# A change to a kernel

A Trainium2 kernel in raw Bass. Each change is traced through the code before it is run; then its result is given, and at the end why.

## The inputs

From the reference program:

~~~python
D_MODEL = 1024
BATCH = 1
SEQ = 256
DEPTH = 1
N_MEM = 256
ROPE_THETA = 10000.0
EPS = 1e-6
MAX_POS_OFFSET = 4096
NEG = -1e30
FORCE = 1e9
GLA_HEADS = 4
GLA_DK = D_MODEL // 2 // GLA_HEADS
GLA_DV = D_MODEL // GLA_HEADS
GLA_RANK = 16
GLA_TAU = 16.0
GLA_CHUNK = 64
NSA_HEADS = 16
NSA_KV_HEADS = 4
NSA_GROUP = NSA_HEADS // NSA_KV_HEADS
NSA_HD = D_MODEL // NSA_HEADS
CMP_LEN = 32
CMP_STRIDE = 16
CMP_HIDDEN = 256
SLC_BLOCK = 64
SLC_TOPN = 16
WINDOW = 512
NSA_Q_BLOCK = 64
N_NSA_BRANCH = 3
MEM_HEADS = 4
MEM_HD = D_MODEL // MEM_HEADS
N_BRANCH = 3
BRANCH_WIDTH = D_MODEL
SPLITS = (
    GLA_HEADS * GLA_DK,
    GLA_HEADS * GLA_DK,
    GLA_HEADS * GLA_DV,
    GLA_RANK,
    GLA_HEADS * GLA_DV,
    NSA_HEADS * NSA_HD,
    6 * NSA_KV_HEADS * NSA_HD,
    NSA_HEADS * N_NSA_BRANCH,
    NSA_HEADS * NSA_HD,
    MEM_HEADS * MEM_HD,
    MEM_HEADS * MEM_HD,
    N_BRANCH * D_MODEL,
)
D_IN = sum(SPLITS)
kernel_name = "hybrid_gla_nsa_memory_gated_block"
~~~

The reference program's inputs, by name, type and shape:

~~~text
x: float32 [1, 256, 1024]
mem: float32 [1, 256, 1024]
positions: int32 [1, 256]
norm_gain: float32 [1, 1024]
mem_norm_gain: float32 [1, 1024]
w_in: float32 [1, 1024, 11840]
w_gla_alpha: float32 [1, 16, 512]
b_gla_alpha: float32 [1, 512]
gla_out_norm: float32 [1, 256]
nsa_q_norm: float32 [1, 64]
nsa_k_norm: float32 [1, 3, 64]
pe_cmp_k: float32 [1, 32, 64]
pe_cmp_v: float32 [1, 32, 64]
w_cmp_k1: float32 [1, 32, 64, 256]
w_cmp_k2: float32 [1, 256, 64]
w_cmp_v1: float32 [1, 32, 64, 256]
w_cmp_v2: float32 [1, 256, 64]
w_mem_kv: float32 [1, 1024, 2048]
mem_q_norm: float32 [1, 256]
mem_k_norm: float32 [1, 256]
w_branch: float32 [1, 3, 1024, 1024]
w_out: float32 [1, 1024, 1024]
~~~

## The kernel

This version passes the check below. Parts that the changes do not touch are left out, as marked.

~~~python
from contextlib import ExitStack
import numpy as np
import concourse.bass as bass
from concourse import mybir
P = 128
SEQ, D, MEM = 256, 1024, 256
NT = SEQ // P
KB = D // P
NCOL = 512
GH, DK, DV, RANK, TAU, CHUNK = 4, 128, 256, 16, 16.0, 64
NH, NKV, HD = 16, 4, 64
HALF = HD // 2
NCMP, CSTRIDE, CLEN, CHID = 15, 16, 32, 256
NP_ = 16
MH, MHD = 4, 256
EPS, NEG = 1e-6, -1e30
SPLITS = (GH * DK, GH * DK, GH * DV, RANK, GH * DV, NH * HD, 6 * NKV * HD, NH * 3, NH * HD, MH * MHD, MH * MHD, 3 * D)
COL = [sum(SPLITS[:i]) for i in range(len(SPLITS))]
# ... lines 19 to 26 left out
F32, F32R, BF16 = mybir.dt.float32, mybir.dt.float32r, mybir.dt.bfloat16
U8, I32 = mybir.dt.uint8, mybir.dt.int32
ALU = mybir.AluOpType
ACT = mybir.ActivationFunctionType
AX = mybir.AxisListType.X
TABLE_SET = {ACT.Exp: "natural_log_exp_and_others", ACT.Ln: "natural_log_exp_and_others",
             ACT.Silu: "silu_and_others", ACT.Sin: "silu_and_others", ACT.Sigmoid: "sigmoid_and_others",
             ACT.Gelu_apprx_tanh: "gelu_apprx_tanh_and_others"}
JOBS = ["kv0", "kv1", "kv2", "nq0", "nq1", "small", "cmp0", "cmp1", "gq0", "gk0", "gv0", "gv1", "gg0", "gg1",
        "mgb0", "mgb1", "ng0", "ng1", "zb0", "zb1", "mga0", "mga1", "mg0", "mg1", "za0", "za1", "mq0", "mq1",
        "mk0", "mk1", "mv0", "mv1", "mgm0", "mgm1", "zm0", "zm1", "out0", "out1"]
PIECES = {j: 4 for j in JOBS}
PIECES["small"] = 1
PIECES["cmp0"] = PIECES["cmp1"] = 2
TICK_OF = {}
TICKS = []
for _j in JOBS:
    TICK_OF[_j] = len(TICKS)
    TICKS += [(_j, s) for s in range(PIECES[_j])]
NTICK = len(TICKS)
# ... lines 47 to 65 stand in the diff
            at("act", T + t, "kv_square", b, t)
            at("dve", T + t, "kv_rope", b, t)
            at("act", T + t, "kv_rstd", b, t)
            at("pool", T + t, "kv_finish", b, t)
            at("pe", T + t + 1, "k_turn", b, t)
            at("act", T + t + 1, "k_turned", b, t)
    for t in range(NT):
        at("pe", end["kv0"] + 2 + t, "vc_turn", t)
        at("act", end["kv0"] + 2 + t, "vc_turned", t)
    for kind in range(2):
        at("pool", end["kv0"] + 4 + kind, "cmp_blocks", kind)
    for i in range(2):
        T = end[f"nq{i}"]
        for t in range(NT):
            at("act", T, "q_square", i, t)
            at("dve", T, "q_rope", i, t)
            at("pool", T, "q_finish", i, t)
            at("pe", T + t + 1, "q_turn", i, t)
            at("act", T + t + 1, "q_turned", i, t)
    at("act", end["nq1"] + 2, "q_rstd")
    T = end["small"]
    at("act", T, "small_out")
    at("dve", T, "gates")
    for kind in range(2):
        T = end[f"cmp{kind}"]
        at("act", T, "cmp_gelu", kind)
        at("pe", T + 1, "cmp_turn", kind)
        at("dve", T + 1, "cmp_turned", kind)
    T = end["cmp1"] + 1
    at("pe", T + 1, "kc")
    at("dve", T + 1, "kc_out")
    at("pool", T + 1, "vc_spread")
    at("pe", T + 2, "vc")
    at("dve", T + 2, "vc_out")
    for t in range(NT):
        at("pe", T + 2 + t, "cs", t)
        at("dve", T + 2 + t, "cs_max", t)
        at("act", T + 2 + t, "cs_exp", t)
        at("dve", T + 3 + t, "cs_sum", t)
        at("pe", T + 4 + t, "cs_turn", t)
        at("dve", T + 4 + t, "cs_turned", t)
        for u in range(2):
            at("pe", T + 5 + t * 2 + u, "o", 0, t, u)
            at("dve", T + 5 + t * 2 + u, "o_out", 0, t, u)
    T = T + 6
    order = []
    for b in (1, 2):
        for t in range(NT):
            for u in range(2):
                for s in range(2 if t == 0 else 4):
                    order.append((b, t, u, s))
    for n, key in enumerate(order):
        b, t, u, s = key
        at("pe", T + n, "s", *key)
        at("dve", T + n, "s_max", *key)
        at("act", T + n, "s_exp", *key)
        at("pe", T + n + 2, "p_turn", *key)
        at("dve", T + n + 2, "p_turned", *key)
        at("pe", T + n + 3, "pv", *key)
        if s == (1 if t == 0 else 3):
            at("dve", T + n + 4, "o_out", b, t, u)
    nsa_end = T + len(order) + 4
    for lv in range(7):
        at("pool", end["gq0"] + 2 * lv, "level_mask", lv)
    for job in ("gq0", "gk0"):
        at("act", end[job], "gqk_out", job)
    for i in range(2):
        for t in range(NT):
            at("dve", end[f"gv{i}"] + t, "gv_out", i, t)
            at("act", end[f"gg{i}"] + t // 2, "silu", f"gg{i}", t)
            at("pool", end[f"gg{i}"] + 1 + t, "gla_gain", i, t)
    T = end["gg0"]
    for z in range(2):
        at("pe", T + 1 + z, "z", z)
        at("act", T + 1 + z, "z_abs", z)
        at("dve", T + 1 + z, "z_min", z)
    at("act", T + 3, "z_log")
    at("dve", T + 3, "cumsum")
    T = max(nsa_end, end["gg1"]) + 1
    at("act", T, "chunk_exp_q")
# ... lines 146 to 149 left out
    T = T + 2
    for n, lv in enumerate(levels):
        L = T + 2 * n
        if lv not in ("diag", "chunk"):
            at("dve", L - 2, "level_diff", lv)
            if lv != "tiles":
                at("act", L - 2, "level_exp", lv)
                at("dve", L - 1, "level_k", lv)
                at("pool", L - 1, "level_q", lv)
# ... lines 159 to 161 left out
    T = T + 2 * len(levels)
# ... lines 163 to 166 left out
    gla_end = T + 4
    for i in range(2):
        for t in range(NT):
            at("act", end[f"ng{i}"], "silu", f"ng{i}", t)
            at("dve", end[f"ng{i}"], "nsa_gate", i, t)
    for c in ("b", "a", "m"):
        for i in range(2):
            for t in range(NT):
                T = {"b": end[f"ng{i}"] + t, "a": gla_end + 1 + 2 * i + t, "m": end["mv1"] + 5 + 2 * i + t}[c]
                at("pe", T, "y_turn", c, i, t)
                at("act", T, "y_hi", c, i, t)
                at("dve", T, "y_lo", c, i, t)
                at("act", end[f"mg{c}{i}"], "merge", c, i, t)
                at("dve", end[f"z{c}{i}"] + t // 2, "mix", c, i, t)
                if c != "b":
                    at("pool" if c != "m" else "dve", end[f"z{c}{i}"] + t // 2, "mix_add", c, i, t)
    T = end["mg1"] + 4
# ... lines 184 to 188 left out
    T = end["za1"] - 2
# ... lines 190 to 207 left out
    T = end["mv1"]
    for n in range(4):
        key = (n % 2, n // 2)
        at("pe", T + n, "ms", *key)
        at("dve", T + n, "ms_max", *key)
        at("act", T + n, "ms_exp", *key)
        at("pe", T + n + 1, "mp_turn", *key)
        at("dve", T + n + 1, "mp_turned", *key)
        at("pe", T + n + 2, "mo", *key)
        at("dve", T + n + 2, "mo_out", *key)
# ... lines 218 to 225 left out
    return {e: [sorted(tick, key=lambda item: URGENCY.get((e, item[0]), 0)) for tick in ticks]
            for e, ticks in plan.items()}
PLAN = make_plan()
def keys_of(engine, step):
    return [key for tick in PLAN[engine] for s, key in tick if s == step]
class Signal:
    def __init__(self, sem, keys, per=1):
        self.sem, self.per = sem, per
        self.place = {k: n for n, k in enumerate(keys)}
    def of(self, *key, part=None):
        return self.place[key] * self.per + (self.per if part is None else part + 1)
# ... lines 237 to 246 left out
RING_STEPS = ("vec_turn", "xt_turn", "k_turn", "vc_turn", "q_turn", "cmp_turn", "kc", "vc", "cs",
              "cs_turn", "s", "p_turn", "z", "level", "go", "y_turn", "mt_turn", "mq_sum",
              "mk_sum", "ms", "mp_turn", "mo")
def ring_plan():
    uses = [("vec_turn", ())] + [("xt_turn", (g,)) for g in range(4)]
    uses += [(s, k) for tick in PLAN["pe"] for s, k in tick if s in RING_STEPS]
    bank = {use: RING_BANKS[n % len(RING_BANKS)] for n, use in enumerate(uses)}
    before = {use: uses[n - len(RING_BANKS)] if n >= len(RING_BANKS) else None for n, use in enumerate(uses)}
    return bank, before
def layer(nc, x, mem, positions, norm_gain, mem_norm_gain, w_in, w_gla_alpha, b_gla_alpha, gla_out_norm,
# ... lines 257 to 260 left out
    with ctx:
        def sb(name, shape, dt=F32):
            return ctx.enter_context(nc.sbuf_tensor(name, shape, dt))
        def sem(name):
            return ctx.enter_context(nc.semaphore(name))
        raw = sb("raw", [P, RAW_SLOTS, 4, NCOL])
        whi = sb("whi", [P, SPLIT_SLOTS, 2 * NCOL], F32R)
        wlo = sb("wlo", [P, SPLIT_SLOTS, 2 * NCOL], F32R)
# ... lines 269 to 372 left out
        x_in = [sem(f"x_in{t}") for t in range(NT)]
        vec_in, small_in, mem_in = sem("vec_in"), sem("small_in"), sem("mem_in")
        raw_in = [sem(f"raw_in{i}") for i in range(RAW_SLOTS)]
        small_w = sem("small_w")
# ... lines 377 to 387 stand in the diff
        out_units = [k[:3] for tick in PLAN["pe"] for s, k in tick if s == "o" or (s == "pv" and k[3] == 0)]
        k_turn_done = Signal(sem("k_turn_done"), keys_of("pe", "k_turn"))
        vc_turn_done = Signal(sem("vc_turn_done"), keys_of("pe", "vc_turn"))
        q_turn_done = Signal(sem("q_turn_done"), keys_of("pe", "q_turn"))
# ... lines 392 to 410 left out
        kv_square_done = Signal(sem("kv_square_done"), keys_of("act", "kv_square"))
        kv_rstd_done = Signal(sem("kv_rstd_done"), keys_of("act", "kv_rstd"))
        k_turned_done = Signal(sem("k_turned_done"), keys_of("act", "k_turned"))
        vc_turned_done = Signal(sem("vc_turned_done"), keys_of("act", "vc_turned"))
        q_square_done = Signal(sem("q_square_done"), keys_of("act", "q_square"))
        q_turned_done = Signal(sem("q_turned_done"), keys_of("act", "q_turned"))
        q_rstd_done = Signal(sem("q_rstd_done"), keys_of("act", "q_rstd"))
        small_out_done = Signal(sem("small_out_done"), keys_of("act", "small_out"))
        cmp_gelu_done = Signal(sem("cmp_gelu_done"), keys_of("act", "cmp_gelu"))
        cs_exp_done = Signal(sem("cs_exp_done"), keys_of("act", "cs_exp"))
        s_exp_done = Signal(sem("s_exp_done"), keys_of("act", "s_exp"))
# ... lines 422 to 439 left out
        kv_rope_done = Signal(sem("kv_rope_done"), keys_of("dve", "kv_rope"))
        q_rope_done = Signal(sem("q_rope_done"), keys_of("dve", "q_rope"))
        gates_done = Signal(sem("gates_done"), keys_of("dve", "gates"))
        cmp_turned_done = Signal(sem("cmp_turned_done"), keys_of("dve", "cmp_turned"))
        kc_out_done = Signal(sem("kc_out_done"), keys_of("dve", "kc_out"))
        vc_out_done = Signal(sem("vc_out_done"), keys_of("dve", "vc_out"))
        cs_max_done = Signal(sem("cs_max_done"), keys_of("dve", "cs_max"))
        cs_sum_done = Signal(sem("cs_sum_done"), keys_of("dve", "cs_sum"))
        cs_turned_done = Signal(sem("cs_turned_done"), keys_of("dve", "cs_turned"))
        s_max_done = Signal(sem("s_max_done"), keys_of("dve", "s_max"))
        p_turned_done = Signal(sem("p_turned_done"), keys_of("dve", "p_turned"))
        o_out_done = Signal(sem("o_out_done"), keys_of("dve", "o_out"))
# ... lines 452 to 473 left out
        kv_finish_done = Signal(sem("kv_finish_done"), keys_of("pool", "kv_finish"))
        q_finish_done = Signal(sem("q_finish_done"), keys_of("pool", "q_finish"))
        cmp_blocks_done = Signal(sem("cmp_blocks_done"), keys_of("pool", "cmp_blocks"), per=4)
        vc_spread_done = Signal(sem("vc_spread_done"), keys_of("pool", "vc_spread"), per=4)
        gla_gain_done = Signal(sem("gla_gain_done"), keys_of("pool", "gla_gain"))
        level_q_done = Signal(sem("level_q_done"), keys_of("pool", "level_q"))
# ... lines 480 to 484 left out
        kv_sum_done = Signal(sem("kv_sum_done"), keys_of("dve", "kv_rope"))
        q_sum_done = Signal(sem("q_sum_done"), keys_of("dve", "q_rope"))
        x_norm_done = Signal(sem("x_norm_done"), [(0,), (1,)])
        xt_lo_done = Signal(sem("xt_lo_done"), [(g,) for g in range(4)])
# ... lines 489 to 491 left out
        mix_add_pool = Signal(sem("mix_add_pool"), keys_of("pool", "mix_add"))
        mix_add_dve = Signal(sem("mix_add_dve"), keys_of("dve", "mix_add"))
        ring_readers = {
            "vec_turn": vec_turned_done,
            "xt_turn": xt_lo_done,
            "k_turn": k_turned_done,
# ... lines 498 to 517 left out
        def ring(name, *key):
            return ps[:, ring_bank[(name, key)], :]
        def ring_reader(name, *key):
            return ring_readers[ring_before[(name, key)][0]].sem
        def ring_read(name, *key):
            before, its_key = ring_before[(name, key)]
            return ring_readers[before].of(*its_key)
        def job_end(job):
            return piece_done.of(TICK_OF[job] + PIECES[job] - 1)
        def job_bank(job, t):
            return ps[:, (JOBS.index(job) % 2) * 2 + t, :]
        def job_readers(job):
# ... lines 530 to 533 left out
            if job == "small":
# ... lines 535 to 537 left out
            if job in ("gq0", "gk0"):
# ... lines 539 to 541 left out
            if job[:2] in ("gg", "ng") or job in ("mg0", "mg1"):
# ... lines 543 to 555 left out
        for j in JOBS:
            if j == "small":
                loads.append((j, 0, 1))
# ... lines 559 to 562 left out
        load_of = {TICK_OF[j] + s0 + d: n for n, (j, s0, k) in enumerate(loads) for d in range(k)}
        def raw_piece(tick):
            job, s = TICKS[tick]
            slot = load_of[tick] % RAW_SLOTS
            if job == "small":
                return raw[:, slot, 0:2, :].rearrange("p k n -> p (k n)")[:, 0:KB * SMALL]
            return raw[:, slot, 2 * (s % 2):2 * (s % 2) + 2, :].rearrange("p k n -> p (k n)")
        def split_width(tick):
            return KB * SMALL if TICKS[tick][0] == "small" else 2 * NCOL
        def raw_sem(tick):
            return raw_in[load_of[tick] % RAW_SLOTS]
        def raw_value(tick):
            return (load_of[tick] // RAW_SLOTS + 1) * 16
        block = ctx.enter_context(nc.Block())
        @block.sync
        def _(sp):
            for t in range(NT):
                sp.dma_start(xtok[:, t, :], x[0, t * P:(t + 1) * P, :]).then_inc(x_in[t], 16)
            def weights(n):
                job, s0, k = loads[n]
                slot = n % RAW_SLOTS
                if n >= RAW_SLOTS:
                    j0, p0, k0 = loads[n - RAW_SLOTS]
                    for tick in range(TICK_OF[j0] + p0, TICK_OF[j0] + p0 + k0):
                        if is_split(tick):
                            m = order_of[tick]
                            sp.wait_ge(hi_made.sem, hi_made.of(m))
                            sp.wait_ge(lo_made(m).sem, lo_made(m).of(m))
                        else:
                            sp.wait_ge(piece_done.sem, piece_done.of(tick))
                if job == "small":
# ... lines 594 to 613 left out
                else:
                    c0 = {"kv": C_NKV, "nq": C_NQ, "gq": C_GQ, "gk": C_GK, "gv": C_GV, "gg": C_GG, "ng": C_NGATE,
# ... lines 616 to 635 left out
            for kind, w in enumerate((w_cmp_k2, w_cmp_v2)):
                for c in range(2):
                    sp.dma_start(w2[:, kind, :, c, :], w[0].rearrange("(b f) d -> f b d", f=P)).then_inc(small_in, 16)
            for n in range(1, len(loads)):
                if loads[n][0] == "za0" and loads[n][1] == 0:
# ... lines 641 to 655 left out
        def _(pe):
            def turn(bank, sources):
                for n, src in enumerate(sources):
# ... lines 659 to 661 left out
            def piece(tick):
                job, s = TICKS[tick]
                first, last = s == 0, s == PIECES[job] - 1
                if first and JOBS.index(job) >= 2:
                    for reader, key in job_readers(JOBS[JOBS.index(job) - 2]):
                        pe.wait_ge(reader.sem, reader.of(*key))
                if job.startswith("cmp"):
                    kind = int(job[3])
                    pe.wait_ge(raw_sem(tick), raw_value(tick))
                    if first:
                        pe.wait_ge(cmp_blocks_done.sem, cmp_blocks_done.of(kind))
                    w = raw[:, load_of[tick] % RAW_SLOTS, :, :].rearrange("p a n -> p (a n)")
                    for c in range(8):
                        ins = pe.matmul(job_bank(job, 0)[0:60, 0:CHID], blocks[:, kind, 8 * s + c, :],
                                        w[:, c * CHID:(c + 1) * CHID], start=(first and c == 0),
                                        stop=(last and c == 7))
                    ins.then_inc(piece_done.sem, 1)
                    return
                n = order_of[tick]
                pe.wait_ge(hi_made.sem, hi_made.of(n))
                pe.wait_ge(lo_made(n).sem, lo_made(n).of(n))
                slot = n % SPLIT_SLOTS
                kn, width = (KB, SMALL) if job == "small" else (2, NCOL)
                hi = whi[:, slot, 0:kn * width].rearrange("p (k n) -> p k n", k=kn)
                lo = wlo[:, slot, 0:kn * width].rearrange("p (k n) -> p k n", k=kn)
                if job[0] == "z" or job[:2] in ("mk", "mv"):
                    ah, al = yth, ytl
                else:
                    ah, al = xth, xtl
                if s == 0:
                    if job == "mk0":
                        for g in range(4):
                            pe.wait_ge(mt_lo_done.sem, mt_lo_done.of(g))
                    if job == "kv0":
                        pe.wait_ge(xt_lo_done.sem, xt_lo_done.of(3))
                if (job[0] == "z" or job == "out0") and s % 2 == 0:
                    for t in range(NT):
                        pe.wait_ge(y_lo_done.sem, y_lo_done.of(job[1] if job[0] == "z" else "out", s // 2, t))
                for d in range(kn):
                    k = 2 * s + d if job != "small" else d
                    start, stop = k == 0, k == KB - 1
                    if job in CHAN:
# ... lines 704 to 711 left out
                    elif job == "small":
# ... lines 713 to 732 left out
                ins.then_inc(piece_done.sem, 1)
            def k_turn(b, t):
                pe.wait_ge(kv_finish_done.sem, kv_finish_done.of(b, t))
                pe.wait_ge(ring_reader("k_turn", b, t), ring_read("k_turn", b, t))
                turn(ring("k_turn", b, t), [kdup[:,
# ... lines 738 to 748 left out
            def cmp_turn(kind):
                pe.wait_ge(cmp_gelu_done.sem, cmp_gelu_done.of(kind))
                pe.wait_ge(ring_reader("cmp_turn", kind), ring_read("cmp_turn", kind))
                turn(ring("cmp_turn", kind), [hid[:, kind,
# ... lines 753 to 786 left out
            def out_free(b, t, u):
                n = out_units.index((b, t, u))
# ... lines 789 to 796 left out
            def s(b, t, u, q):
# ... lines 798 to 805 left out
                for i, h8 in enumerate(unit_heads(t, q)):
# ... lines 807 to 820 left out
            def pv(b, t, u, q):
# ... lines 822 to 826 left out
                for i, h8 in enumerate(unit_heads(t, q)):
# ... lines 828 to 842 left out
            def level(lv, t):
                if lv == "diag":
                    k, q = kg, qg
                    pe.wait_ge(gqk_out_done.sem, gqk_out_done.of("gk0"))
# ... lines 847 to 943 left out
            steps = {f.__name__: f for f in (k_turn, vc_turn, q_turn, cmp_turn, kc, vc, cs, cs_turn, o, s, p_turn, pv,
# ... lines 945 to 955 left out
            for tick in range(len(PLAN["pe"])):
                if tick < NTICK:
                    piece(tick)
                for name, key in PLAN["pe"][tick]:
                    steps[name](*key)
        def job_pair(job):
            b0 = (JOBS.index(job) % 2) * 2
            return ps[:, b0:b0 + 2, :]
        @block.scalar
        def _(act):
            act_links = Count()
            loaded = [None]
            def f(out_, in_, func, **kw):
                if TABLE_SET.get(func, loaded[0]) != loaded[0]:
                    loaded[0] = TABLE_SET[func]
                    act.preload_act_table_set(loaded[0])
                return act.activation(out_, in_, func, **kw)
            def hi_half(tick):
                n = order_of[tick]
                act.wait_ge(raw_sem(tick), raw_value(tick))
# ... lines 976 to 982 stand in the diff
                act.wait_ge(act_chain, act_links.next())
                return f(out_, out_, ACT.Exp, scale=-0.5, **({"bias": bias} if bias is not None else {}))
            def kv_square(b, t):
                act.wait_ge(piece_done.sem, job_end(f"kv{b}"))
# ... lines 987 to 997 left out
            def kv_rstd(b, t):
                act.wait_ge(kv_sum_done.sem, kv_sum_done.of(b, t))
                rsqrt(rsk[:, b, t, :], ssk[:, b, t, :], HD).then_inc(kv_rstd_done.sem, 1)
            def k_turned(b, t):
                act.wait_ge(k_turn_done.sem, k_turn_done.of(b, t))
                dst = ct[:, 0] if b == 0 else kt[:, b - 1]
                act.copy(dst[:, :, t * P:(t + 1) * P], ring("k_turn", b, t).rearrange("p (g s) -> p g s",
                        g=NKV)).then_inc(k_turned_done.sem, 1)
            def vc_turned(t):
# ... lines 1007 to 1009 left out
            def q_square(i, t):
                act.wait_ge(piece_done.sem, job_end(f"nq{i}"))
# ... lines 1012 to 1016 left out
            def q_turned(i, t):
# ... lines 1018 to 1020 left out
            def q_rstd():
                act.wait_ge(q_sum_done.sem, q_sum_done.of(1, 1))
                rsqrt(rsq[:, :, :], ssq[:, :, :], HD, bias=ln_scale[:, 0:1]).then_inc(q_rstd_done.sem, 1)
            def small_out():
                act.wait_ge(piece_done.sem, job_end("small"))
                act.copy(lrt[:, :], job_bank("small", 0)[0:RANK, 0:SEQ])
                g = job_bank("small", 1)[:, 0:128].rearrange("p (t n) -> p t n", t=NT)[:, :, 0:NH * 3]
                f(gates[:, :, :], g, ACT.Exp, scale=-1.0).then_inc(small_out_done.sem, 1)
            def cmp_gelu(kind):
                act.wait_ge(piece_done.sem, job_end(f"cmp{kind}"))
                f(hid[:, kind, :], job_bank(f"cmp{kind}", 0)[0:60, 0:CHID],
                        ACT.Gelu_apprx_tanh).then_inc(cmp_gelu_done.sem, 1)
            def cs_exp(t):
                act.wait_ge(cs_max_done.sem, cs_max_done.of(t))
                f(csc[:, t, :, :], csc[:, t, :, :], ACT.Exp).then_inc(cs_exp_done.sem, 1)
            def s_exp(b, t, u, q):
# ... lines 1037 to 1044 left out
                for i, h8 in enumerate(unit_heads(t, q)):
# ... lines 1046 to 1050 left out
            def gqk_out(job):
                act.wait_ge(piece_done.sem, job_end(job))
                dst = (qg if job == "gq0" else kg).rearrange("p h s -> p (h s)")
                src = job_pair(job).rearrange("p b n -> p (b n)")
                act.mul(dst, src, DK ** -0.5 if job == "gq0" else 1.0).then_inc(gqk_out_done.sem, 1)
            def silu(job, t):
                act.wait_ge(piece_done.sem, job_end(job))
                i = int(job[2])
                cols = slice(i * NCOL, (i + 1) * NCOL)
                if job[0] == "g":
                    act.wait_ge(piece_done.sem, piece_done.of(TICK_OF["cmp1"] + 1))
# ... lines 1062 to 1110 left out
            def y_hi(c, i, t):
                act.wait_ge(y_turn_done.sem, y_turn_done.of(c, i, t))
                last_user = {"b": None, "a": "zb1", "m": "mv1", "out": "mgm1"}[c]
                if last_user:
                    act.wait_ge(piece_done.sem,
# ... lines 1116 to 1118 left out
            def merge(c, i, t):
                act.wait_ge(piece_done.sem, job_end(f"mg{c}{i}"))
# ... lines 1121 to 1135 left out
            def mt_hi(g):
                act.wait_ge(mt_turn_done.sem, mt_turn_done.of(g))
                act.wait_ge(piece_done.sem, job_end("za1"))
# ... lines 1139 to 1142 left out
            def mq_square(i):
                act.wait_ge(piece_done.sem, job_end(f"mq{i}"))
# ... lines 1145 to 1152 left out
            def mk_square(i):
                act.wait_ge(piece_done.sem, job_end(f"mk{i}"))
# ... lines 1155 to 1161 left out
            def ms_exp(t, hp):
# ... lines 1163 to 1166 left out
                    act.wait_ge(mp_turn_done.sem, n - 1)
                for i in range(2):
                    h = 2 * hp + i
                    ins = f(mprobs[:, n % 2, i * MEM:(i + 1) * MEM], ring("ms", t, hp)[:, i * MEM:(i + 1) * MEM],
                            ACT.Exp, bias=nbias[:, n % 4, i:i + 1], scale=rsmq[:, h, t:t + 1],
# ... lines 1172 to 1178 stand in the diff
            act.preload_act_table_set(loaded[0])
            act.wait_ge(consts, 2)
            for t in range(NT):
                act.wait_ge(x_in[t], 16)
                f(oa[:, t, :], xtok[:, t, :], ACT.Square, accum_out=ssx[:, t:t + 1]).then_inc(act_chain, 1)
                act.wait_ge(act_chain, act_links.next())
            rsqrt(rsx[:, 0:2], ssx[:, 0:2], D).then_inc(x_rstd_done.sem, 1)
            hi_half(0)
            act.wait_ge(vec_turned_done.sem, vec_turned_done.of())
            for g in range(4):
                act.wait_ge(xt_turn_done.sem, xt_turn_done.of(g))
                for k in range(2):
                    ins = f(xth[:, 2 * g + k, :], ring("xt_turn", g)[:, k * SEQ:(k + 1) * SEQ], ACT.Copy,
                            scale=gain[:, 2 * g + k:2 * g + k + 1])
                ins.then_inc(xt_hi_done.sem, 1)
            for tick in range(1, AHEAD):
                hi_half(tick)
            act.wait_ge(angles_done.sem, angles_done.of())
            f(sines, ang[:, 3], ACT.Sin)
            f(ang[:, 2], ang[:, 3], ACT.Abs).then_inc(act_chain, 1)
# ... lines 1199 to 1206 stand in the diff
        def _(dve):
            dve_links = Count()
            tt, ts, stt = dve.tensor_tensor, dve.tensor_scalar, dve.scalar_tensor_tensor
            def lo_half(tick):
# ... lines 1211 to 1217 stand in the diff
            def halves(bank, n, v, t):
                w = n * HD
                x = bank[:, 0:w].rearrange("p (h a d) -> p h a d", h=n, a=2)
                ra = rope_a[:, 0:w].rearrange("p (h a d) -> p h a d", h=n, a=2)
                rb = rope_b[:, 0:w].rearrange("p (h a d) -> p h a d", h=n, a=2)
# ... lines 1223 to 1227 left out
            def kv_rope(b, t):
# ... lines 1229 to 1236 left out
            def q_rope(i, t):
# ... lines 1238 to 1250 left out
            def cmp_turned(kind):
                dve.wait_ge(cmp_turn_done.sem, cmp_turn_done.of(kind))
                src = ring("cmp_turn", kind)[:, 0:256].rearrange("p (f n) -> p f n", f=2)[:, :, 0:60]
                dve.tensor_copy(hid_t[:, kind, :, :], src).then_inc(cmp_turned_done.sem, 1)
            def kc_out():
# ... lines 1256 to 1261 left out
            def vc_out():
# ... lines 1263 to 1267 left out
            def cs_max(t):
                dve.wait_ge(cs_done.sem, cs_done.of(t))
                dve.wait_ge(q_rstd_done.sem, q_rstd_done.of())
# ... lines 1271 to 1278 left out
            def cs_sum(t):
# ... lines 1280 to 1284 left out
            def cs_turned(t):
                dve.wait_ge(cs_turn_done.sem, cs_turn_done.of(t))
                dve.tensor_copy(cpt[:, t, :, :], ring("cs_turn", t)[:, 0:256].rearrange("p (u q) -> p u q",
                        u=2)).then_inc(cs_turned_done.sem, 1)
            def s_max(b, t, u, q):
                nh, nk = (4, P) if t == 0 else (2, 2 * P)
                n = s_max_done.place[(b, t, u, q)]
                dve.wait_ge(s_done.sem, s_done.of(b, t, u, q))
                if n >= 4:
                    dve.wait_ge(s_exp_done.sem, n - 3)
                dve.tensor_reduce(smax[:, n % 4, 0:nh], ring("s", b, t, u, q).rearrange("p (h k) -> p h k", h=nh),
                                       AX, ALU.max).then_inc(dve_chain, 1)
                dve.wait_ge(dve_chain, dve_links.next())
                h = unit_heads(t, q)
                hs = slice(8 * u + h[0], 8 * u + h[-1] + 1, 2)
                stt(nbias[:, n % 4, 0:nh], smax[:, n % 4, 0:nh], -1.0, rsq[:, t, hs], ALU.mult,
                        ALU.mult).then_inc(s_max_done.sem, 1)
            def p_turned(b, t, u, q):
# ... lines 1303 to 1307 left out
            def o_out(b, t, u):
# ... lines 1309 to 1317 left out
                dve.wait_ge(dve_chain, dve_links.next())
                g = gates[:, t, :].rearrange("p (h b) -> p h b", b=3)[:, hs, b]
                tt(oweight[:, :], oweight[:, :], g, ALU.mult).then_inc(dve_chain, 1)
                dve.wait_ge(dve_chain, dve_links.next())
                w = oweight[:, :].unsqueeze(2).broadcast_to([P, 8, HD])
                src = ps[:, OUT_BANK, :].rearrange("p (h d) -> p h d", h=8)
                dst = ob[:, t, u * NCOL:(u + 1) * NCOL]
                if b == 0:
                    tt(dst.rearrange("p (h d) -> p h d", h=8), src, w, ALU.mult).then_inc(o_out_done.sem, 1)
                else:
                    tt(oprod.rearrange("p (h d) -> p h d", h=8), src, w, ALU.mult).then_inc(dve_chain, 1)
                    dve.wait_ge(dve_chain, dve_links.next())
                    tt(dst, dst, oprod, ALU.add).then_inc(o_out_done.sem, 1)
            def gv_out(i, t):
                dve.wait_ge(piece_done.sem, job_end(f"gv{i}"))
# ... lines 1333 to 1359 left out
            def chunk_mult():
# ... lines 1361 to 1365 left out
                dve.wait_ge(gqk_out_done.sem, gqk_out_done.of("gk0"))
# ... lines 1367 to 1429 left out
            def nsa_gate(i, t):
                dve.wait_ge(silu_done.sem, silu_done.of(f"ng{i}", t))
# ... lines 1432 to 1439 left out
            def mix(c, i, t):
                dve.wait_ge(merge_done.sem, merge_done.of(c, i, t))
                dve.wait_ge(piece_done.sem, job_end(f"z{c}{i}"))
# ... lines 1443 to 1454 left out
            def mix_add(c, i, t):
# ... lines 1456 to 1487 left out
            def mv_out(i, t):
                dve.wait_ge(piece_done.sem, job_end(f"mv{i}"))
                dve.wait_ge(go_done.sem, go_done.of(1, 1))
                dve.tensor_copy(mv[:, t, i * NCOL:(i + 1) * NCOL], job_bank(f"mv{i}", t)).then_inc(mv_out_done.sem, 1)
            def ms_max(t, hp):
                n = ms_max_done.place[(t, hp)]
                dve.wait_ge(ms_done.sem, ms_done.of(t, hp))
                if n == 0:
                    dve.wait_ge(s_exp_done.sem, s_exp_done.of(*keys_of("act", "s_exp")[-1]))
# ... lines 1497 to 1515 left out
                              ALU.mult)
                ins.then_inc(mo_out_done.sem, 1)
            def final(i, t):
                dve.wait_ge(piece_done.sem, job_end(f"out{i}"))
# ... lines 1520 to 1526 stand in the diff
            dve.wait_ge(vec_turn_done.sem, vec_turn_done.of())
            dve.tensor_copy(vect[:, :], ring("vec_turn")[:, 0:56]).then_inc(dve_chain, 1)
            dve.wait_ge(dve_chain, dve_links.next())
            tt(mqk_gain[:, :], vect[:, 20:22], vect[:, 22:24], ALU.mult).then_inc(vec_turned_done.sem, 1)
            dve.wait_ge(x_rstd_done.sem, x_rstd_done.of())
            for t in range(NT):
                ts(ob[:, t, :], xtok[:, t, :], rsx[:, t:t + 1], None, ALU.mult).then_inc(x_norm_done.sem, 1)
            for g in range(4):
                dve.wait_ge(xt_hi_done.sem, xt_hi_done.of(g))
                for k in range(2):
                    ins = stt(xtl[:, 2 * g + k, :], ring("xt_turn", g)[:, k * SEQ:(k + 1) * SEQ],
                              gain[:, 2 * g + k:2 * g + k + 1], xth[:, 2 * g + k, :].bitcast(F32), ALU.mult,
                              ALU.subtract)
                ins.then_inc(xt_lo_done.sem, 1)
            lo_half(0)
            lo_half(1)
            dve.wait_ge(small_in, 16 * 10)
            dve.tensor_copy(ang[:, 3, :, 0:1], pos_i[:, :].unsqueeze(2)).then_inc(dve_chain, 1)
            dve.wait_ge(dve_chain, dve_links.next())
            dve.tensor_copy(ang[:, 2, :, 0:1], ang[:, 3, :, 0:1]).then_inc(dve_chain, 1)
            dve.wait_ge(dve_chain, dve_links.next())
            for t in range(NT):
                ts(ang[:, 0, t, :], inv[:, :], ang[:, 2, t, 0:1], None, ALU.mult).then_inc(dve_chain, 1)
                dve.wait_ge(dve_chain, dve_links.next())
            ts(ang[:, 1], ang[:, 0], 1.0 / TWO_PI, MAGIC, ALU.mult, ALU.add).then_inc(dve_chain, 1)
            dve.wait_ge(dve_chain, dve_links.next())
            ts(ang[:, 1], ang[:, 1], MAGIC, None, ALU.subtract).then_inc(dve_chain, 1)
            dve.wait_ge(dve_chain, dve_links.next())
            stt(ang[:, 2], ang[:, 1], -C1, ang[:, 0], ALU.mult, ALU.add).then_inc(dve_chain, 1)
            dve.wait_ge(dve_chain, dve_links.next())
            stt(ang[:, 0], ang[:, 1], -C2, ang[:, 2], ALU.mult, ALU.add).then_inc(dve_chain, 1)
# ... lines 1558 to 1565 stand in the diff
        def _(pool):
            pool_links = Count()
            tt = pool.tensor_tensor
            def lo_half(tick):
# ... lines 1570 to 1576 stand in the diff
                pool.wait_ge(lo_made_pool.sem, lo_made_pool.of(order_of[tick]))
            def kv_finish(b, t):
                pool.wait_ge(kv_rope_done.sem, kv_rope_done.of(b, t))
                tt(rope_a[:, 0:256], rope_a[:, 0:256], rope_b[:, 0:256], ALU.add).then_inc(pool_chain, 1)
                pool.wait_ge(pool_chain, pool_links.next())
# ... lines 1582 to 1589 left out
            def q_finish(i, t):
# ... lines 1591 to 1593 left out
            def cmp_blocks(kind):
                if kind == 0:
# ... lines 1596 to 1598 left out
                for l in range(2):
                    d = slice(l * HD, (l + 1) * HD)
                    tokens = ct[d, kind].rearrange("p g (b o) -> p g b o", o=CSTRIDE)
                    for c1 in range(2):
                        src = tokens[:, :, c1:c1 + NCMP, l::2]
                        pe_ = vect[d, 24 + 16 * kind + 8 * c1:32 + 16 * kind + 8 * c1]
                        pe_ = pe_.unsqueeze(1).unsqueeze(1).broadcast_to([HD, NKV, NCMP, 8])
                        dst = blocks[d, kind, 8 * c1:8 * c1 + 8, :].rearrange("p c (g n) -> p g n c", g=NKV)
                        ins = tt(dst, src, pe_, ALU.add)
                        ins.then_inc(cmp_blocks_done.sem, 1)
                        pool.wait_ge(cmp_blocks_done.sem, cmp_blocks_done.of(kind, part=2 * l + c1))
            def vc_spread():
# ... lines 1611 to 1618 left out
            def gla_gain(i, t):
# ... lines 1620 to 1624 left out
            def level_q(lv):
                pool.wait_ge(level_exp_done.sem, level_exp_done.of(lv))
                pool.wait_ge(gqk_out_done.sem, gqk_out_done.of("gk0"))
# ... lines 1628 to 1637 left out
            def mix_add(c, i, t):
# ... lines 1639 to 1642 left out
            def level_mask(lv):
# ... lines 1644 to 1654 left out
                select(v, [[-2 * half, nb], [0, 2]] + inner, 0, 1, 0.0).then_inc(pool_chain, 1)
                pool.wait_ge(pool_chain, pool_links.next())
                select(v, [[2 * half, nb], [0, 2]] + inner, half - 1, -1, 0.0).then_inc(pool_chain, 1)
                pool.wait_ge(pool_chain, pool_links.next())
                select(v, [[0, nb], [1, 2]] + inner, -1, 0, 0.0).then_inc(pool_chain, 1)
# ... lines 1660 to 1666 stand in the diff
            def part(ins, n):
                ins.then_inc(consts, 1)
                pool.wait_ge(consts, n)
            pool.memset(ident[:, :], 0.0).then_inc(pool_chain, 1)
            pool.wait_ge(pool_chain, pool_links.next())
# ... lines 1672 to 1709 left out
                    pool.wait_ge(pool_chain, pool_links.next())
                    tt(rope_s[:, v, :, a, :], sines, g[:, 1 - a:2 - a, :].broadcast_to([P, NT, HALF]),
                            ALU.mult).then_inc(pool_chain, 1)
                    pool.wait_ge(pool_chain, pool_links.next())
# ... lines 1714 to 1723 stand in the diff
        "w_mem_kv", "mem_q_norm", "mem_k_norm", "w_branch", "w_out"]
def kernel(**inputs):
    import concourse.bacc as bacc
    from concourse.bass_utils import run_bass_kernel_spmd
# ... lines 1728 to 1731 left out
    for name, a in arrays.items():
        feed[f"in_{name}"] = a
        args.append(nc.dram_tensor(f"in_{name}", a.shape, mybir.dt.from_np(a.dtype), kind="ExternalInput").ap())
    args.append(nc.dram_tensor("out_0", (1, SEQ, D), F32, kind="ExternalOutput").ap())
# ... lines 1736 to 1738 left out
~~~

## The check

Each version is built for the chip and then run in the instruction-level simulator with its race detector on. The run must end, and the outputs must be finite and agree with the reference within bounds. A version can fail by a data race, a semaphore race, a deadlock, NaN or inf, wrong values, a read of memory that it has not written, or a refusal by the build. The simulator fills memory that was never written with NaN and refuses most reads of bytes that still belong to an earlier tile.

## Change 1, to the kernel above

~~~diff
--- before.py
+++ after.py
@@ -47,19 +47,25 @@
 GEMMS = [j for j in JOBS]
 CHAN = ("gq0", "gk0", "mq0", "mq1", "mk0", "mk1")
 BRANCH = {"a": 0, "b": 1, "m": 2}
-RAW_SLOTS, SPLIT_SLOTS, AHEAD = 3, 4, 2
+RAW_SLOTS, SPLIT_SLOTS, AHEAD = 3, 4, 3
 POOL_EVERY = 3
 def is_split(tick):
     return not TICKS[tick][0].startswith("cmp")
 def lo_on_pool(n):
     return n % POOL_EVERY == 1 and n > 2 * POOL_EVERY
-LATER = {}
-URGENCY = {}
+LATER = {('dve', 'o_out'): -1, ('pe', 'k_turn'): 1, ('act', 'k_turned'): 1, ('dve', 'lo_half'): 2, ('pool', 'lo_half'): 0}
+URGENCY = {('act', 's_exp'): 2}
+SPLITS = [tick for tick in range(NTICK) if is_split(tick)]
 def make_plan():
     plan = {e: [[] for _ in range(NTICK + 12)] for e in ("pe", "act", "dve", "pool")}
     def at(engine, tick, step, *key):
-        plan[engine][tick + LATER.get((engine, step), 0)].append((step, key))
+        later = LATER.get((engine, step), 0) + (LATER.get((engine, step, key[0]), 0) if key else 0)
+        plan[engine][max(tick + later, 0)].append((step, key))
     end = {j: TICK_OF[j] + PIECES[j] for j in JOBS}
+    for tick in range(AHEAD, NTICK):
+        if is_split(tick):
+            at("act", tick - AHEAD, "hi_half", tick)
+            at("pool" if lo_on_pool(SPLITS.index(tick)) else "dve", tick - AHEAD, "lo_half", tick)
     for b in range(3):
         T = end[f"kv{b}"]
         for t in range(NT):
@@ -377,11 +383,10 @@
         out_written = sem("out_written")
         consts = sem("consts")
         act_chain, dve_chain, pool_chain = sem("act_chain"), sem("dve_chain"), sem("pool_chain")
-        splits = [n for n in range(NTICK) if is_split(n)]
-        order_of = {tick: n for n, tick in enumerate(splits)}
-        hi_made = Signal(sem("hi_made"), [(n,) for n in range(len(splits))])
-        lo_made_dve = Signal(sem("lo_made_dve"), [(n,) for n in range(len(splits)) if not lo_on_pool(n)])
-        lo_made_pool = Signal(sem("lo_made_pool"), [(n,) for n in range(len(splits)) if lo_on_pool(n)])
+        order_of = {tick: n for n, tick in enumerate(SPLITS)}
+        hi_made = Signal(sem("hi_made"), [(n,) for n in range(len(SPLITS))])
+        lo_made_dve = Signal(sem("lo_made_dve"), [(n,) for n in range(len(SPLITS)) if not lo_on_pool(n)])
+        lo_made_pool = Signal(sem("lo_made_pool"), [(n,) for n in range(len(SPLITS)) if lo_on_pool(n)])
         piece_done = Signal(sem("piece_done"), [(n,) for n in range(NTICK)])
         def lo_made(n):
             return lo_made_pool if lo_on_pool(n) else lo_made_dve
@@ -976,7 +981,7 @@
                 if TICKS[tick][0] == "small":
                     act.wait_ge(small_w, 16)
                 if n >= SPLIT_SLOTS:
-                    act.wait_ge(piece_done.sem, piece_done.of(splits[n - SPLIT_SLOTS]))
+                    act.wait_ge(piece_done.sem, piece_done.of(SPLITS[n - SPLIT_SLOTS]))
                 act.copy(whi[:, n % SPLIT_SLOTS, 0:split_width(tick)], raw_piece(tick)).then_inc(hi_made.sem, 1)
             def rsqrt(out_, in_, width, bias=None):
                 f(out_, in_, ACT.Ln, bias=eps[:, :], scale=1.0 / width).then_inc(act_chain, 1)
@@ -1172,7 +1177,7 @@
                             accum_out=msum[:, t, h:h + 1])
                 ins.then_inc(ms_exp_done.sem, 1)
             steps = {g.__name__: g for g in (
-                kv_square, kv_rstd, k_turned, vc_turned, q_square, q_turned, q_rstd, small_out, cmp_gelu, cs_exp,
+                hi_half, kv_square, kv_rstd, k_turned, vc_turned, q_square, q_turned, q_rstd, small_out, cmp_gelu, cs_exp,
                 s_exp, gqk_out, silu, z_abs, z_log, chunk_exp_q, chunk_exp_k, level_exp, go_rstd, y_hi, merge,
                 mem_square, mem_rstd, mt_hi, mq_square, mq_rstd, mk_square, mk_rstd, ms_exp)}
             loaded[0] = TABLE_SET[ACT.Exp]
@@ -1199,8 +1204,6 @@
             act.wait_ge(act_chain, act_links.next())
             f(cosines, ang[:, 2], ACT.Sin, scale=-1.0, bias=half_pi[:, :]).then_inc(sincos_done.sem, 1)
             for tick in range(len(PLAN["act"])):
-                if tick + AHEAD < NTICK and is_split(tick + AHEAD):
-                    hi_half(tick + AHEAD)
                 for name, key in PLAN["act"][tick]:
                     steps[name](*key)
         @block.vector
@@ -1211,7 +1214,7 @@
                 n = order_of[tick]
                 dve.wait_ge(hi_made.sem, hi_made.of(n))
                 if n >= SPLIT_SLOTS:
-                    dve.wait_ge(piece_done.sem, piece_done.of(splits[n - SPLIT_SLOTS]))
+                    dve.wait_ge(piece_done.sem, piece_done.of(SPLITS[n - SPLIT_SLOTS]))
                 w, slot = split_width(tick), n % SPLIT_SLOTS
                 dve.tensor_tensor(wlo[:, slot, 0:w], raw_piece(tick), whi[:, slot, 0:w].bitcast(F32),
                                   ALU.subtract).then_inc(lo_made_dve.sem, 1)
@@ -1520,7 +1523,7 @@
                 y = xtok[:, t, i * NCOL:(i + 1) * NCOL]
                 tt(y, job_bank(f"out{i}", t), y, ALU.add).then_inc(final_done.sem, 1)
             steps = {g.__name__: g for g in (
-                kv_rope, q_rope, cmp_turned, kc_out, vc_out, cs_max, cs_sum, cs_turned, s_max, p_turned, o_out,
+                lo_half, kv_rope, q_rope, cmp_turned, kc_out, vc_out, cs_max, cs_sum, cs_turned, s_max, p_turned, o_out,
                 gv_out, z_min, cumsum, chunk_k, chunk_mult, level_diff, level_k, level_take, go_out, nsa_gate, y_lo,
                 mix, mix_add, mem_norm, mt_lo, mq_out, mk_out, mk_norm, mv_out, ms_max, mp_turned, mo_out, final)}
             steps["gates"] = gates_
@@ -1558,8 +1561,6 @@
             dve.wait_ge(dve_chain, dve_links.next())
             stt(ang[:, 3], ang[:, 1], -C3, ang[:, 0], ALU.mult, ALU.add).then_inc(angles_done.sem, 1)
             for tick in range(len(PLAN["dve"])):
-                if tick + AHEAD < NTICK and is_split(tick + AHEAD) and not lo_on_pool(order_of[tick + AHEAD]):
-                    lo_half(tick + AHEAD)
                 for name, key in PLAN["dve"][tick]:
                     steps[name](*key)
         @block.gpsimd
@@ -1570,7 +1571,7 @@
                 n = order_of[tick]
                 pool.wait_ge(hi_made.sem, hi_made.of(n))
                 if n >= SPLIT_SLOTS:
-                    pool.wait_ge(piece_done.sem, piece_done.of(splits[n - SPLIT_SLOTS]))
+                    pool.wait_ge(piece_done.sem, piece_done.of(SPLITS[n - SPLIT_SLOTS]))
                 w, slot = split_width(tick), n % SPLIT_SLOTS
                 pool.tensor_tensor(wlo[:, slot, 0:w], raw_piece(tick), whi[:, slot, 0:w].bitcast(F32),
                                   ALU.subtract).then_inc(lo_made_pool.sem, 1)
@@ -1660,7 +1661,7 @@
                 pool.wait_ge(pool_chain, pool_links.next())
                 pool.tensor_copy(lmask[:, lv, :], lmask_f[:, :]).then_inc(pool_chain, 1)
                 pool.wait_ge(pool_chain, pool_links.next())
-            steps = {g.__name__: g for g in (level_mask, kv_finish, q_finish, cmp_blocks, vc_spread, gla_gain, level_q, mix_add)}
+            steps = {g.__name__: g for g in (lo_half, level_mask, kv_finish, q_finish, cmp_blocks, vc_spread, gla_gain, level_q, mix_add)}
             def select(tile, pattern, base, mult, fill, op=ALU.is_ge):
                 return pool.affine_select(out=tile, in_=tile, pattern=pattern, compare_op=op, fill=fill, base=base,
                                           channel_multiplier=mult)
@@ -1714,10 +1715,8 @@
             pool.tensor_scalar(rope_s[:, :, :, 0, :], rope_s[:, :, :, 0, :], -1.0, None,
                     ALU.mult).then_inc(rope_tables_done.sem, 1)
             pool.wait_ge(rope_tables_done.sem, rope_tables_done.of())
-            for tick in range(-AHEAD, len(PLAN["pool"])):
-                if tick + AHEAD < NTICK and is_split(tick + AHEAD) and lo_on_pool(order_of[tick + AHEAD]):
-                    lo_half(tick + AHEAD)
-                for name, key in PLAN["pool"][tick] if tick >= 0 else []:
+            for tick in range(len(PLAN["pool"])):
+                for name, key in PLAN["pool"][tick]:
                     steps[name](*key)
 _INS = ["x", "mem", "positions", "norm_gain", "mem_norm_gain", "w_in", "w_gla_alpha", "b_gla_alpha", "gla_out_norm",
         "nsa_q_norm", "nsa_k_norm", "pe_cmp_k", "pe_cmp_v", "w_cmp_k1", "w_cmp_k2", "w_cmp_v1", "w_cmp_v2",
~~~

### Trace

1. The hunks in order.
 - Constants: `AHEAD` 2 to 3; `LATER` and `URGENCY` filled; the module name `SPLITS` rebound to the list of split ticks; `at` gains a clamp and a per-key offset; `hi_half` and `lo_half` enter the plan for `range(AHEAD, NTICK)`.
 - Signals: local `splits` becomes `SPLITS` in `order_of`, `hi_made`, `lo_made_dve`, `lo_made_pool`.
 - Scalar: the slot wait uses `SPLITS`; `hi_half` joins `steps`; the in-loop call goes.
 - Vector: the same for `lo_half`.
 - GpSimd: the same, and the loop starts at 0 instead of `-AHEAD`.
 Touched by the split steps: `whi` and `wlo` (4 slots), `raw` (3 slots) and those semaphores. No shape or PSUM bank changes.

2. Does rebinding `SPLITS` spoil the column offsets? `COL = [sum(SPLITS[:i]) ...]` runs at import, above the new assignment, so `COL` holds the column offsets. `is_split` and `NTICK` exist before the new list, and `make_plan()` runs after it. In the printed lines every later `SPLITS` means ticks. Left-out lines might use the old name; nothing printed does.

3. Tick numbers. kv0 to kv2 take ticks 0-11, nq0 12-15, nq1 16-19, small 20, cmp0 21-22, cmp1 23-24. `SPLITS` therefore starts 0..20 and then 25 onwards: order n equals the tick up to 20, then tick minus 4. `lo_on_pool(n)` needs n % 3 == 1 and n > 6, so pool orders are 7, 10, 13, and so on. Orders 0-6 all belong to the vector engine.

4. Who makes the high halves? The scalar prologue has `hi_half(0)` and `for tick in range(1, AHEAD): hi_half(tick)`, which with `AHEAD` 3 gives ticks 0, 1, 2. The plan continues with tick 3 at scalar tick 0, 4 at 1, 5 at 2. No gap: `hi_made` reaches n + 1 exactly when order n is done.

5. Who makes the low halves on the vector engine? Its prologue is printed and lies in no hunk: `lo_half(0)` then `lo_half(1)`, two literal calls. The removed loop called `lo_half(tick + AHEAD)` from tick 0, which with `AHEAD` 2 began at 2. The new plan begins at `range(AHEAD, NTICK)`, that is at 3. The calls are now 0, 1, 3, 4, 5, 6, 8, ... Is tick 2 made elsewhere? `lo_on_pool(2)` is false, and the pool's low halves come only from the plan, the first being order 7. So no printed call writes the low half of order 2.

6. Does the missing call stop PE at piece 2, or let it through? `lo_made_dve` lists every non-pool order, so key 2 has place 2 and `of(2)` is 3. PE's `piece(2)` has `pe.wait_ge(hi_made.sem, hi_made.of(n))`, value 3, met by `hi_half(2)`. Then it waits for `lo_made_dve` >= 3. The prologue gives 1 and 2. The third increment is `lo_half(3)`, planned at 3 - 3 + 2 = vector tick 2. That call waits for `hi_made` >= 4, which `hi_half(3)` at scalar tick 0 supplies; n = 3 is below `SPLIT_SLOTS`, so it has no `piece_done` wait. It writes `wlo` slot 3 and raises the count to 3. The printed vector steps before it do not block: `kv_rope` first appears at tick 4.

7. What does `piece(2)` then read? `slot = n % SPLIT_SLOTS` is 2, so `lo` is `wlo[:, 2, 0:1024]`. The writers of `wlo` slot 2 are `lo_half` of orders 2, 6, 10, and so on. Order 2 is never made. Order 6 waits for `piece_done.of(SPLITS[2])`, i.e. until `piece(2)` has finished. The slot is therefore unwritten on every schedule when `piece(2)` runs. The matmul lines are left out, but PE waits on both halves, binds `lo`, and the split product needs both; nothing printed writes `wlo` under another name. The simulator's fill there is NaN.

8. Is there an ordering fault besides? The increments of `lo_made_dve` come from one engine and waits are met one call late. For orders after 2, `piece(n)` waits for the next vector low half, which the Trainium skill's strict-FIFO statement for VectorE puts behind order n's. The raw reuse waits in `weights` are late in the same way, so no buffer is overwritten early. No data race closes there.

9. Could a hang come before tick 2? The scalar prologue issues `hi_half(1)` and `hi_half(2)` before waiting on `angles_done`. The vector prologue needs `hi_made` 1 and 2 for its two low halves, then makes the angles. Nothing in that chain waits on PE's pieces; raw loads 0 and 1 of job kv0 have fresh slots. PE therefore reaches `piece(2)`.

10. What does the off-by-one count do later? `T = end["cmp1"] + 1` is 26. PE's `o` for (0, 0, 0) is at tick 31 and its `o_out`, moved by -1, at vector tick 30. `piece(31)` is order 27; pool orders below it are 7, 10, 13, 16, 19, 22, 25, so its place is 20 and it waits for 21. With one call missing, order 27 gives only 20. Order 28 is the pool's; order 29 (tick 33, vector tick 32) gives 21. If the left-out start of `o_out` waits for PE's `o`, the vector engine sits at tick 30 while PE sits in `piece(31)`: a cycle. Regardless, the final vector order's value is never reached. This hang lies far behind tick 2.

11. The remaining places. The pool loop from 0 loses nothing, since its first low half is order 7 at tick 4. `k_turn` and `k_turned` shift together by one. `URGENCY` puts `s_exp` last within its scalar tick, so planned `hi_half` calls stay ahead of it. The clamp in `at` never meets a negative tick in the printed plan for `o_out`.

12. Weighing. The certain and earliest fault is `piece(2)` reading `wlo` slot 2, let through by `lo_half(3)`'s increment although nobody wrote the slot. A hang from the short count would follow about 29 ticks later. The forecast is a failure by a read of memory never written, possibly surfacing as a NaN report.

Verdict before the run: it reads memory that it has not written, or goes out of bounds (chance of passing: 2 in 100).

### Result

The version read memory that it had not written, or went out of bounds.

~~~text
RuntimeError: Attempt to read data for sbuf tensor wlo (id: 8) accessed memory that's uninitialized
~~~

## Trying a fix

Steps 5 and 7 found this fault: the message's uninitialized `wlo` is slot 2, read by `piece(2)` because the vector prologue stops at `lo_half(1)` while the plan starts at `AHEAD`, now 3. The repair must supply every vector low half below `AHEAD`, keeping the counts in order.

~~~diff
--- before.py
+++ after.py
@@ -1542,6 +1542,6 @@
                               ALU.subtract)
                 ins.then_inc(xt_lo_done.sem, 1)
-            lo_half(0)
-            lo_half(1)
+            for tick in range(AHEAD):
+                lo_half(tick)
             dve.wait_ge(small_in, 16 * 10)
             dve.tensor_copy(ang[:, 3, :, 0:1], pos_i[:, :].unsqueeze(2)).then_inc(dve_chain, 1)
~~~

Order 2 now writes slot 2 before the planned order 3, so each count again names its own slot, and the shortfall of step 10 disappears. `hi_half(2)` precedes the scalar wait on `angles_done`, so the added call closes no cycle there. The remaining risk is a deadlock or race from the moved plan steps, chiefly `o_out` one tick before PE's `o`; the printed order puts the needed `lo_half` first, so passing is likelier than not. Chance of passing: 84 in 100.

The patched version passed the check.

The pass confirms that order 2's low half was the missing one. Every hunk of the change stays and no overlap is given up. The cause gives slot 2 and `piece(2)` as the message's, but the message names only `wlo`; both come from the code, and the read itself leans on left-out matmul lines. Putting `lo_half(2)` into the plan at vector tick 0 would mend it too. The patched version was not run on a chip.

## Why change 1 failed

The deciding rule, from the code: the vector engine's prologue calls must cover every one of its orders below the plan's start. Before the change the loop's first call, at `tick + AHEAD` = 2, met the two literal calls exactly.

A chip would be harmed (not run): piece 2 would multiply whatever the slot held, and by the printed waits the count, one short for good, would later stall PE.

The trace in hindsight. The forecast was right; steps 5 to 7 decided it.

Step 10 places the stall wrongly: "the vector engine sits at tick 30 while PE sits in `piece(31)`". It comes earlier, by printed waits. Tick 20 is order 20, place 15, and waits for 16; calls through order 20 give 15. The vector engine's next low half is order 21, tick 25, which waits for `hi_half(25)`, planned at scalar tick 22. Scalar tick 21 holds `small_out`, which waits for piece 20, so the cycle closes there. Step 12's "about 29 ticks later" is therefore 18.

Step 1's "No shape or PSUM bank changes" is also wrong about the ring. With `k_turn` one PE tick later, `vc_turn` of 0 comes before `k_turn` of (0, 1), so in `ring_plan` these two uses exchange their places in the rotation over `RING_BANKS`, whose value is left out. The waits on earlier readers come from the same plan, and the fault does not turn on this.

The first result does not show that later hang. The patched version has neither the gap nor the short count: every low half is made. Step 7 inferred the left-out matmuls; step 10's cycle leaned on a left-out start of `o_out`.

To carry over. When a loop that makes staged pieces starts at a constant which a change raises, list the pieces made by literal prologue calls on each engine and check that together they leave no gap. A counting semaphore lets a later piece's increment stand in for the missing one.
